# A change to a kernel

A Trainium2 kernel in Tile for eight cores. Each change is traced through the code before it is run; then its result is given, and at the end why.

## The inputs

From the reference program:

~~~python
D_MODEL = 1024
BATCH = 1
SEQ = 1024
DEPTH = 2
DEC_BATCH = 1
DEC_SEQ = 512
PAST_LEN = 128
GRID_W = 64
Q_BLOCK = 128
EPS = 1e-6
ROPE_THETA = 10000.0
NEG_INF = -1e30
A_HEADS = 8
A_HEAD_DIM = 64
DILATED_CONFIGS = ((128, 1), (512, 4), (2048, 16))
MLA_HEADS = 8
MLA_Q_RANK = 256
MLA_KV_RANK = 128
MLA_NOPE_DIM = 64
MLA_ROPE_DIM = 32
MLA_V_DIM = 64
C_HEADS = 16
C_KV_HEADS = 4
C_HEAD_DIM = 64
A_WIDTH = A_HEADS * A_HEAD_DIM
B_WIDTH = MLA_HEADS * MLA_V_DIM
AB_WIDTH = A_WIDTH + B_WIDTH
SPLIT_AB = list(np.cumsum([A_WIDTH, A_WIDTH, A_WIDTH, MLA_Q_RANK, MLA_KV_RANK, MLA_ROPE_DIM]))
IN_AB = 3 * A_WIDTH + MLA_Q_RANK + MLA_KV_RANK + MLA_ROPE_DIM + AB_WIDTH
C_WIDTH = C_HEADS * C_HEAD_DIM
C_KV_WIDTH = C_KV_HEADS * C_HEAD_DIM
SPLIT_C = list(np.cumsum([C_WIDTH, C_KV_WIDTH, C_KV_WIDTH]))
IN_C = C_WIDTH + 2 * C_KV_WIDTH + C_WIDTH
N_EVEN_LAYERS = (DEPTH + 1) // 2
N_ODD_LAYERS = DEPTH // 2
kernel_name = "hybrid_dilated_mla_axial_gqa_encoder"
def setup_float32(seed: int = 0) -> dict:
    key = jax.random.key(0)
    ks = jax.random.split(key, 16)
    def w(k, shape, fan_in):
        return jax.random.normal(k, shape, jnp.float32) * (fan_in ** -0.5)
    def gain(k, shape):
        return 1.0 + 0.05 * jax.random.normal(k, shape, jnp.float32)
    return {
        "x_prompt": jax.random.normal(ks[0], (BATCH, SEQ, D_MODEL), jnp.float32),
        "x_sample": jax.random.normal(ks[1], (DEC_BATCH, DEC_SEQ, D_MODEL), jnp.float32),
        "norm_pre": gain(ks[2], (DEPTH, D_MODEL)),
        "norm_post": gain(ks[3], (DEPTH, D_MODEL)),
        "w_in_ab": w(ks[4], (N_EVEN_LAYERS, D_MODEL, IN_AB), D_MODEL),
        "mla_q_norm": gain(ks[5], (N_EVEN_LAYERS, MLA_Q_RANK)),
        "w_uq": w(ks[6], (N_EVEN_LAYERS, MLA_Q_RANK, MLA_HEADS * (MLA_NOPE_DIM + MLA_ROPE_DIM)), MLA_Q_RANK),
        "mla_kv_norm": gain(ks[7], (N_EVEN_LAYERS, MLA_KV_RANK)),
        "w_ukv": w(ks[8], (N_EVEN_LAYERS, MLA_KV_RANK, MLA_HEADS * (MLA_NOPE_DIM + MLA_V_DIM)), MLA_KV_RANK),
        "w_out_ab": w(ks[9], (N_EVEN_LAYERS, AB_WIDTH, D_MODEL), AB_WIDTH),
        "w_in_c": w(ks[10], (N_ODD_LAYERS, D_MODEL, IN_C), D_MODEL),
        "c_q_norm": gain(ks[11], (N_ODD_LAYERS, C_HEAD_DIM)),
        "c_k_norm": gain(ks[12], (N_ODD_LAYERS, C_HEAD_DIM)),
        "w_out_c": w(ks[13], (N_ODD_LAYERS, C_WIDTH, D_MODEL), C_WIDTH),
    }
def setup_float32(seed=0):
    import zlib
    import numpy as np
    out = dict(_drawn_inputs(seed))
    spreads = {}
    factors = {'mla_q_norm': 3.33}
    for name, (base, spread) in spreads.items():
        noise = np.random.default_rng([zlib.crc32(name.encode()), seed]).standard_normal(out[name].shape)
        drawn = base * np.exp(spread * noise) if base else spread * noise
        out[name] = __import__('jax').numpy.asarray(drawn.astype(out[name].dtype))
    for name, factor in factors.items():
        out[name] = (out[name] * factor).astype(out[name].dtype)
    return out
def setup_inputs():
    return {k: jnp.asarray(v).astype(jnp.bfloat16) for k, v in setup_float32(0).items()}
~~~

## The kernel

This version passes the check below. Parts that the changes do not touch are left out, as marked.

~~~python
import contextlib
import numpy as np
import concourse.bass as bass
import concourse.tile as tile
from concourse import mybir
F32, BF16, F16, I32 = mybir.dt.float32, mybir.dt.bfloat16, mybir.dt.float16, mybir.dt.int32
AF = mybir.ActivationFunctionType
ALU = mybir.AluOpType
AX = mybir.AxisListType
GROUPS = [list(range(8))]
EPS = 1e-6
SHARD = ("core_a", "core_b", "hbm")
TOK = ((0, 128), (128, 64))
WARM = 10
def input_shard_spec():
    return {
        "x_prompt": (None, SHARD, None),
        "x_sample": (None, SHARD, None),
    }
def _tables():
    fr = 10000.0 ** (-np.arange(16) / 16.0)
    rope = np.zeros((8, 128, 576), np.float32)
# ... lines 23 to 40 left out
        cs, sn = np.cos(ang), np.sin(ang)
# ... lines 42 to 44 left out
        ks = (64 * (p // 16) + p % 16)[:, None] + 16 * np.arange(4)[None]
        ds = ks[:, :, None] - (64 * c + np.arange(64))[None, None]
        d = np.abs(np.concatenate([dp.reshape(128, 1024), ds.reshape(128, 256)], 1))
        mult = (d <= 64).astype(int) + ((d % 4 == 0) & (d <= 256)) + (d % 16 == 0)
# ... lines 49 to 52 left out
class Net:
    def __init__(self, tc, ins, outs, safe):
        self.tc, self.nc, self.ins, self.outs, self.safe = tc, tc.nc, ins, outs, safe
        self.n = 0
        self.par = 0
    def nm(self, s):
        self.n += 1
        return f"{'f' if self.safe else 'k'}{s}_{self.n}"
    def sb(self, shape, dt, tag, bufs=1):
        return self.pool.tile(shape, dt, name=self.nm(tag), tag=tag, bufs=bufs)
    def pb(self, shape=(128, 512), dt=F32):
        return self.psum.tile(list(shape), dt, name=self.nm("b"), tag="b", bufs=4)
    def ps(self):
        return self.psum.tile([128, 1024], F32, name=self.nm("s"), tag="s", bufs=2)
    def acopy(self, out, in_, scale=None):
        if scale is None:
            self.nc.scalar.copy(out, in_)
        else:
            self.nc.scalar.activation(out, in_, AF.Copy, scale=scale)
    def vcopy(self, out, in_, scale=None):
        if scale is None:
            self.nc.vector.tensor_copy(out, in_)
        else:
            self.nc.vector.tensor_scalar(out, in_, scale, None, op0=ALU.mult)
    def filler(self, n):
        z = self.ps()
        for i in range(2 * n):
            self.mm(z[:, 0:256], self.zlhs, self.zrhs)
    def mm(self, out, lhsT, rhs, start=True, stop=True):
        self.nc.tensor.matmul(out, lhsT=lhsT, rhs=rhs, start=start, stop=stop)
    def rstd(self, ms, n, eps=EPS):
        nc = self.nc
        rows = ms.shape[0]
        t = self.sb([rows, n], F32, f"rs_t{n}", 2)
        r = self.sb([rows, n], F32, f"rs_r{n}", 4)
        nc.vector.tensor_scalar(t[:], ms, eps, None, op0=ALU.add)
        nc.gpsimd.tensor_tensor(out=r[:], in0=t[:], in1=self.neghalf[:rows, :n], op=ALU.pow)
        return r
    def regroup(self, out, in_):
        self.nc.gpsimd.tensor_copy(
            out.rearrange("p j (r i) -> p j r i", r=8), in_.rearrange("p r (j i) -> p j r i", j=4)
        )
    @contextlib.contextmanager
    def exchange(self, outs, stream=None):
        with self.tc.collective(
            replica_groups=GROUPS, shared_outs=outs, sems=len(outs), stream=self.nm(stream) if stream else None
        ) as cc:
            i = iter(range(len(outs)))
            def send(out, in_, pattern="R p f -> S p R f"):
                k = next(i)
                inc = cc.remote_dma_broadcast_einops(out, in_, remote_sem=cc.sems[k], repeat=pattern)
                sent = cc.last_trigger
                cc.wait_inc(cc.sems[k], inc, acquire=[out])
                return sent
            yield send
    def after(self, dma, trigger):
        self.tc.add_manual_dep(
            dma.ins, trigger.ins.name,
            mybir.DependencyInfo(mybir.DependencyClass.Sync, mybir.DependencyReason.DATA), reason="send first",
        )
    def expo(self, S, groups, nk, nq, scale=1.0, bias=None):
        nc = self.nc
        P = self.sb([128, 1024], BF16, "P", 3 if self.safe else 4)
        if not self.safe:
            if bias is None:
                nc.scalar.activation(P[:], S[:], AF.Exp, scale=scale)
            else:
                h, o, w, zc = bias
                nc.scalar.activation(P[:], S[:], AF.Exp, scale=scale, accum_out=self.zraw[:, zc : zc + 1])
                pv = P[:].rearrange("p (g k) -> p g k", g=groups)
                nc.vector.tensor_tensor(out=pv, in0=pv, in1=self.E[:, h : h + groups, o : o + w], op=ALU.mult)
            return P
        sb = self.sb([128, 1024], F32, "safe_s", 1)
        nc.vector.tensor_scalar(sb[:], S[:], scale, None, op0=ALU.mult)
        if bias is not None:
            h, o, w, zc = bias
            for g in range(groups):
                b = self.sb([128, 1024], F32, "safe_b", 1)
                nc.vector.scalar_tensor_tensor(
                    b[:, :w], in0=self.dist[:, 0, o : o + w], scalar=float(2.0 ** -(h + g + 1)),
                    in1=self.dist[:, 2, o : o + w], op0=ALU.mult, op1=ALU.add,
                )
                v = sb[:, g * w : (g + 1) * w]
                nc.vector.tensor_tensor(out=v, in0=v, in1=b[:, :w], op=ALU.add)
        for g in range(groups):
            v = sb[:, g * nk * nq : (g + 1) * nk * nq].rearrange("p (k q) -> p k q", k=nk)
# ... lines 139 to 146 left out
            mb = self.pb()
            nc.tensor.matmul(mb[:, :nq], lhsT=self.ones32[:nq, :], rhs=dg[:], start=True, stop=True)
            mbs = self.sb([128, nq], F32, "safe_mb", 1)
            nc.vector.tensor_copy(mbs[:], mb[:, :nq])
# ... lines 151 to 153 left out
        nc.scalar.activation(P[:], sb[:], AF.Exp)
        return P
    def normalize(self, o, z, out, zsave=None, gate=None):
        nc = self.nc
        rows, h = z.shape[0], z.shape[1]
        rz = self.sb([rows, h], F32, "rz", 4)
        nc.vector.reciprocal(rz[:], z)
        if gate is not None:
            nc.vector.tensor_scalar(rz[:], rz[:], gate[0], None, op0=ALU.mult)
        nc.vector.tensor_tensor(
            out=out, in0=o, in1=rz[:].unsqueeze(2).to_broadcast([rows, h, 64]), op=ALU.mult
        )
        if gate is not None:
            nc.vector.tensor_tensor(out=out, in0=out, in1=gate[1], op=ALU.mult)
        if zsave is not None:
            nc.vector.tensor_copy(zsave, z)
    def attend(self, units, hooks={}):
        wait = []
        for u, (score, ex, weighted) in enumerate(units):
            S = self.ps()
            score(S)
            P = self.expo(S, **ex)
            if u in hooks:
                hooks[u]()
            wait.append((weighted, P))
            if len(wait) > 2:
                f, p = wait.pop(0)
                f(p)
        for f, p in wait:
            f(p)
    def prompt_units(self, heads, kT, q, v, dst, scale, zs, bias=False, gate=None):
        st = {}
        def unit(i, h):
            def score(S):
                for R in range(8):
                    self.mm(S[:, R * 128 : R * 128 + 128], kT(h, R), q(h))
            def weighted(P):
                if i == 0:
                    st["o"] = self.pb((128, len(heads), 65))
                o = st["o"]
                for R in range(8):
                    self.mm(o[:, i, :], P[:, R * 128 : R * 128 + 128], v(h, R), R == 0, R == 7)
                if i == len(heads) - 1:
                    self.normalize(o[:, :, 0:64], o[:, :, 64], dst, zs, gate)
            ex = dict(groups=1, nk=8, nq=128, scale=scale, bias=(h, 0, 1024, h) if bias else None)
            return score, ex, weighted
        return [unit(i, h) for i, h in enumerate(heads)]
    def sample_unit(self, heads, kT, q, v, dst, scale, zs, bias=None, gate=None):
        def score(S):
            for i, h in enumerate(heads):
                for j in range(4):
                    self.mm(S[:, (i * 4 + j) * 64 : (i * 4 + j) * 64 + 64], kT(h, j), q(h))
        def weighted(P):
            o = self.pb((128, 4, 65))
            for i, h in enumerate(heads):
                for j in range(4):
                    self.mm(o[:64, i, :], P[:, (i * 4 + j) * 64 : (i * 4 + j) * 64 + 64], v(h, j), j == 0, j == 3)
            self.normalize(o[:64, :, 0:64], o[:64, :, 64], dst, zs, gate)
        ex = dict(groups=4, nk=4, nq=64, scale=scale, bias=bias and (heads[0], 1024, 256, bias))
        return score, ex, weighted
    def out_mm(self, yT, w, t, halves=(0, 1), wide=True, ks=range(8), ys=None):
        o, n = TOK[t]
        if ys is None:
            s = self.ps() if wide else None
            ys = [s[:, half * 512 : half * 512 + 512] if wide else self.pb()[:] for half in halves]
        for y, half in zip(ys, halves):
            for k in ks:
                self.mm(y[:n, :], yT[:, k, o : o + n], w[:, k, half * 512 : half * 512 + 512], k == 0, k == 7)
        return ys
    def out_norm(self, ys, gpost, xs, t, msx=None, mid=None):
        nc = self.nc
        n = TOK[t][1]
        ss = self.sb([n, 2], F32, f"oss{t}")
        tts = []
        for half in range(2):
            jk = self.sb([128, 512], BF16, "jk")
            nc.scalar.activation(
                jk[:n, :], ys[half][:n, :], AF.Square, scale=1024.0 ** -0.5, accum_out=ss[:, half : half + 1]
            )
            tt = self.sb([128, 512], BF16, "th", 2)
            nc.vector.tensor_tensor(
                out=tt[:n, :], in0=ys[half][:n, :], in1=gpost[:n, half * 512 : half * 512 + 512], op=ALU.mult
            )
            tts.append(tt)
        ms = self.sb([n, 1], F32, f"oms{t}")
        nc.vector.scalar_tensor_tensor(ms[:], in0=ss[:, 0:1], scalar=EPS, in1=ss[:, 1:2], op0=ALU.add, op1=ALU.add)
        r = self.sb([n, 1], F32, f"orr{t}")
        nc.gpsimd.tensor_tensor(out=r[:], in0=ms[:], in1=self.neghalf[:n, 0:1], op=ALU.pow)
        if mid is not None:
            mid()
        for half in range(2):
            cs = slice(half * 512, half * 512 + 512)
            nc.vector.scalar_tensor_tensor(
                xs[t][:, cs], in0=tts[half][:n, :], scalar=r[:, 0:1], in1=xs[t][:, cs], op0=ALU.mult, op1=ALU.add
            )
            if msx is not None:
                jk = self.sb([128, 512], BF16, "jk")
                nc.scalar.activation(
                    jk[:n, :], xs[t][:, cs], AF.Square, scale=1024.0 ** -0.5, accum_out=msx[:, half : half + 1]
                )
    def run(self, tabs, flag_out=None):
        engines = {
            mybir.EngineType.PE, mybir.EngineType.Activation, mybir.EngineType.DVE, mybir.EngineType.Pool,
            mybir.EngineType.SP,
        }
        with self.tc.manual_schedule(engines=engines):
            self.body(tabs, flag_out)
    def body(self, tabs, flag_out):
        nc, tc, ins = self.nc, self.tc, self.ins
        rope_d, dist_d = tabs
        sb, mm = self.sb, self.mm
        wab, wc = ins["w_in_ab"][0], ins["w_in_c"][0]
        xs = [sb([128, 1024], BF16, "xp"), sb([64, 1024], BF16, "xs")]
        nc.sync.dma_start(out=xs[0][:], in_=ins["x_prompt"][0])
        nc.sync.dma_start(out=xs[1][:], in_=ins["x_sample"][0])
        def wslab(w, ap, c0, c1, after=None):
            d = nc.sync.dma_start(out=w, in_=ap.rearrange("(k p) c -> p k c", p=128)[:, :, c0:c1])
            if after is not None:
                self.after(d, after)
        def gload(eng, dst, src):
            eng.dma_start(out=dst, in_=src.rearrange("(k p) -> p k", p=128), allow_slow_non_contiguous=True)
        gcol = sb([128, 4, 8], BF16, "gcol")
        warm = sb([128, 1], F32, "warm")
# ... lines 277 to 285 left out
        pid = nc.sync.partition_id()
        rope = sb([128, 576], F32, "rope")
        nc.sync.dma_start(out=rope[:], in_=rope_d[bass.ds(pid, 1)].rearrange("c p f -> p (c f)"))
        self.dist = sb([128, 3, 1280], F16, "dist") if self.safe else sb([128, 2, 1280], F16, "gMk")
        nd = 3 if self.safe else 2
# ... lines 291 to 345 left out
        for t, (o, n) in enumerate(TOK):
            ss = sb([n, 1], F32, f"hss{t}")
            h = sb([n, 1024], BF16, f"xn{t}")
            nc.scalar.activation(h[:], xs[t][:], AF.Square, scale=1024.0 ** -0.5, accum_out=ss[:])
            rr.append(self.rstd(ss[:], 1))
            xn.append(h)
        nc.gpsimd.memset(wgk[:, :, 64:128], 0.0)
        nc.scalar.copy(gc32[:, 2, 0:3], gcol[:, 2, 0:3])
        self.acopy(wgk[:, :, 0:64], wukv[:, :, 0:64], gc32[:, 2, 2:3])
        self.acopy(wg[:], wukv[:, :, 64:128], gc32[:, 2, 2:3])
        tps = []
        for t, (o, n) in enumerate(TOK):
# ... lines 358 to 364 left out
        def bias_exp(*hs):
            for h in hs:
                if not self.safe:
                    nc.scalar.activation(self.E[:, h, :], self.dist[:, 0, :], AF.Exp, scale=float(2.0 ** -(h + 1)))
        def bias_mult(*hs):
            for h in hs:
                if not self.safe:
                    nc.vector.tensor_tensor(out=self.E[:, h, :], in0=self.E[:, h, :], in1=self.dist[:, 1, :], op=ALU.mult)
# ... lines 373 to 383 left out
        cqT = sb([128, 2, 192], BF16, "cqT")
        def ka_pair(m, cp):
            kp = self.pb((128, 2, 192))
            for i in range(2):
                for k in range(8):
                    mm(kp[:, i, :], w_ka[:, k, (m + i) * 128 : (m + i + 1) * 128], hT[:, k, :], k == 0, k == 7)
            cp(sendK[:, m * 192 : (m + 2) * 192], kp[:].rearrange("p a b -> p (a b)"))
# ... lines 391 to 394 left out
            jk = sb([128, 512], BF16, "jk")
# ... lines 396 to 417 left out
        def uq_columns(k):
            for d0, s0, n in ((0, 0, 96), (96, 80, 16), (112, 64, 16)):
                self.vcopy(wuqx[:, k, :, d0 : d0 + n], wuqh[:, k, :, s0 : s0 + n], gc32[:, 2, k : k + 1])
# ... lines 421 to 435 left out
        with self.exchange([gR[64:128], gMvf, gMkf, gK[:], gVs[:]]) as send:
# ... lines 437 to 451 left out
            for m in range(0, 8, 2):
# ... lines 453 to 456 left out
                nc.vector.tensor_tensor(
                    out=qmT[:, m : m + 2, :], in0=qp[:], in1=rope[:, 384:576].unsqueeze(1).to_broadcast([128, 2, 192]),
                    op=ALU.mult,
                )
            ka_pair(2, self.acopy)
            bias_exp(3, 4)
            for t, (o, n) in enumerate(TOK):
                vp = self.pb()
                for k in range(8):
                    mm(vp[:n, :], hT[:, k, o : o + n], w_va[:, k, :], k == 0, k == 7)
                dst = sendKv if t == 0 else sendVs[:, 8:16]
                self.acopy(dst[:, :, 0:64], vp[:n, :].rearrange("p (h c) -> p h c", h=8))
            send(gK[:], sendK[:])
            send(
                gVs[:], sendVs[:].rearrange("p h c -> p (h c)").rearrange_multi_partition("(j p) f -> j p f", j=4),
                "R j p f -> S (R p) j f",
            )
        bias_exp(5, 6, 7)
        for R in range(8):
# ... lines 476 to 479 left out
        wslab(w_gate[:], wab, 1952, 2976, sentK)
        w_o0 = sb([128, 8, 1024], BF16, "w16")
        wslab(w_o0[:], ins["w_out_ab"][0], 0, 1024)
        w_kv1 = sb([128, 8, 512], BF16, "w8")
        wslab(w_kv1[:], wc, 1024, 1536)
        gpost = []
        for l in range(2):
            gpost.append(sb([128, 1024], BF16, f"gpost{l}"))
            nc.sync.dma_start(out=gpost[l][:], in_=ins["norm_post"][l].partition_broadcast(128))
        gload(nc.sync, gcol[:, 1, :], ins["norm_pre"][1])
        gqk = sb([128, 2, 64], BF16, "gqk")
# ... lines 491 to 498 left out
        O = [sb([128, 1024], BF16, "xn0"), sb([64, 1024], BF16, "xn1")]
        yT = sb([128, 8, 192], BF16, "sendM")
        gT = sb([128, 8, 192], BF16, "gT")
        mla_scale = 96.0 ** -0.5
        def Oh(t, c0):
            return O[t][:, c0 : c0 + 256].rearrange("p (h c) -> p h c", h=4)
        def qa_pair(m):
            qp = self.pb((128, 2, 192))
            for i in range(2):
                for k in range(8):
                    mm(qp[:, i, :], w_qa[:, k, (m + i) * 128 : (m + i + 1) * 128], hT[:, k, :], k == 0, k == 7)
            v = qTp[:].rearrange("p (m two) q -> p m two q", two=2)
            self.vcopy(v[0:64, m : m + 2, 0, :], qp[0:64], scale=0.125)
            self.vcopy(v[64:128, m : m + 2, 1, :], qp[64:128], scale=0.125)
        def gate_pair(c):
            g = self.pb((128, 2, 192))
            for i in range(2):
                for k in range(8):
                    mm(g[:, i, :], w_gate[:, k, (c + i) * 128 : (c + i + 1) * 128], hT[:, k, :], k == 0, k == 7)
            th = sb([128, 2, 192], F32, "th", 2)[:]
            nc.scalar.activation(th, g[:], AF.Tanh, scale=0.5)
            nc.vector.scalar_tensor_tensor(gT[:, c : c + 2, :], in0=th, scalar=1.0, in1=g[:], op0=ALU.add, op1=ALU.mult)
        heads = [list(range(4 * hg, 4 * hg + 4)) for hg in range(2)]
        units = []
        for hg in range(2):
            units += self.prompt_units(
                heads[hg], lambda h, R: gMk[:, R, h, 0:128], lambda h: qmT[:, h, 0:128],
                lambda h, R: gMv[:, R, h, :], Oh(0, 512 + hg * 256), mla_scale, zall[:, 0, 4 * hg : 4 * hg + 4],
            )
        for hg in range(2):
            units.append(self.sample_unit(
                heads[hg], lambda h, j: gMs[:, h, j, :], lambda h: qmT[:, h, 128:192],
                lambda h, j: gVs[:, j, h * 65 : h * 65 + 65], Oh(1, 512 + hg * 256), mla_scale,
                zall[:64, 1, 4 * hg : 4 * hg + 4],
            ))
        late = []
        for hg in range(2):
            late.append(self.sample_unit(
                heads[hg], lambda h, j: gKk[:, h // 2, j, :], lambda h: qTp[:, h, 128:192],
                lambda h, j: gVs[:, j, 520 + h * 65 : 585 + h * 65], Oh(1, hg * 256), 1.0,
                zall[:64, 1, 8 + 4 * hg : 12 + 4 * hg], bias=8 + hg,
            ))
        for hg in range(2):
            units += self.prompt_units(
                heads[hg], lambda h, R: gK[:, R, (h // 2) * 192 : (h // 2) * 192 + 128], lambda h: qTp[:, h, 0:128],
                lambda h, R: gK[:, R, 768 + h * 65 : 833 + h * 65], Oh(0, hg * 256), 1.0,
                zall[:, 0, 8 + 4 * hg : 12 + 4 * hg], bias=True,
            )
            if hg == 0:
                units += late
        def gated(t, kk):
            o, n = TOK[t]
            tp = self.pb((128, 4, 128), BF16)
            for k in range(4):
                nc.tensor.transpose(tp[:, k, :n], O[t][:, (kk + k) * 128 : (kk + k + 1) * 128], ident[:n, :n])
            nc.vector.scalar_tensor_tensor(
                yT[:, kk : kk + 4, o : o + n], in0=tp[:, :, :n], scalar=0.5, in1=gT[:, kk : kk + 4, o : o + n],
                op0=ALU.mult, op1=ALU.mult,
            )
        hooks = {
            4: lambda: qa_pair(0), 6: lambda: qa_pair(2), 17: lambda: gate_pair(4),
            18: lambda: (gate_pair(6), gated(0, 4), gated(1, 4)), 19: lambda: gate_pair(0),
        }
        self.attend(units, hooks)
        gate_pair(2)
        w_qg = sb([128, 2, 8, 1024], BF16, "gM")
        w_q1, w_gate1 = w_qg[:, 0], w_qg[:, 1]
        wslab(w_q1, wc, 0, 1024)
        wslab(w_gate1, wc, 1536, 2560)
        w_o1 = sb([128, 8, 1024], BF16, "w16" if self.safe else "wE")
        wslab(w_o1[:], ins["w_out_c"][0], 0, 1024)
        x1 = xs
        hT1 = sb([128, 8, 192], BF16, "hT")
        rx, rh = {}, {}
        def transposed(t):
            o, n = TOK[t]
            for kk in range(0, 8, 4):
                tp = self.pb((128, 4, 128), BF16)
                for k in range(4):
                    nc.tensor.transpose(tp[:, k, :n], x1[t][:, (kk + k) * 128 : (kk + k + 1) * 128], ident[:n, :n])
                nc.vector.tensor_tensor(
                    out=hT1[:, kk : kk + 4, o : o + n], in0=tp[:, :, :n],
                    in1=gcol[:, 1, kk : kk + 4].unsqueeze(2).to_broadcast([128, 4, n]), op=ALU.mult,
                )
        def row_scale(t, msx):
            n = TOK[t][1]
            m = sb([n, 1], F32, f"mx{t}")
            nc.vector.scalar_tensor_tensor(m[:], in0=msx[:, 0:1], scalar=EPS, in1=msx[:, 1:2], op0=ALU.add, op1=ALU.add)
            r = sb([n, 1], F32, f"rx{t}")
            nc.gpsimd.tensor_tensor(out=r[:], in0=m[:], in1=self.neghalf[:n, 0:1], op=ALU.pow)
            h = sb([n, 1], F32, f"rh{t}")
            nc.vector.tensor_scalar(h[:], r[:], 0.5, None, op0=ALU.mult)
            rx[t], rh[t] = r, h
        def qk_rope(x, n, H, t, w, out):
            W = H * 64
            self.par = 1 - self.par
            xv = sb([128, 512], F16, ("wuq", "gR")[self.par])
            nc.scalar.activation(xv[:n, :W], x, AF.Copy, scale=rx[t][:, 0:1])
            sq = sb([128, 512], F16, "wgk")
            ms = sb([128, 8], F32, "qms", 2)
            nc.scalar.activation(sq[:n, :W], xv[:n, :W], AF.Square, scale=0.125)
            t1 = sb([128, 512], F16, ("wg", "qt1")[self.par])
            t2 = sb([128, 512], F16, "sendMv")
            nc.vector.tensor_tensor(
                out=t1[:n, :W].rearrange("p (h d) -> p h d", h=H), in0=xv[:n, :W].rearrange("p (h d) -> p h d", h=H),
                in1=AB[:n, t, w, 0, :].unsqueeze(1).to_broadcast([n, H, 64]), op=ALU.mult,
            )
            nc.vector.tensor_reduce(ms[:n, :H], sq[:n, :W].rearrange("p (h d) -> p h d", h=H), axis=AX.X, op=ALU.add)
            r = self.rstd(ms[:n, :H], H)
            xr = xv[:n, :W].rearrange("p (h a b j) -> p h a b j", h=H, a=2, b=2)
            tv = t2[:n, :W].rearrange("p (h a b j) -> p h a b j", h=H, a=2, b=2)
            bv = AB[:n, t, w, 1, :].rearrange("p (a b j) -> p a b j", a=2, b=2)
            for b in range(2):
                nc.vector.tensor_tensor(
                    out=tv[:, :, :, b, :], in0=xr[:, :, :, 1 - b, :],
                    in1=bv[:, :, b, :].unsqueeze(1).to_broadcast([n, H, 2, 16]), op=ALU.mult,
                )
            nc.vector.tensor_tensor(out=t1[:n, :W], in0=t1[:n, :W], in1=t2[:n, :W], op=ALU.add)
            def scaled():
                if H == 4:
                    ov, iv = out.rearrange("p (h d) -> p h d", h=H), t1[:n, :W].rearrange("p (h d) -> p h d", h=H)
                    rv = r[:n, :H].unsqueeze(2).to_broadcast([n, H, 64])
                else:
                    ov = out.rearrange("p (i two d) -> p two i d", two=2, i=4)
                    iv = t1[:n, :].rearrange("p (two i d) -> p two i d", two=2, i=4)
                    rv = r[:n, :].rearrange("p (two i) -> p two i", two=2).unsqueeze(3).to_broadcast([n, 2, 4, 64])
                nc.vector.tensor_tensor(out=ov, in0=iv, in1=rv, op=ALU.mult)
            return scaled
        AB = sb([128, 2, 2, 2, 64], F16, "wukv")
        for t in range(2):
            for w in range(2):
                g = gqk[:, w, :]
                ro = rope[:, 192 * t : 192 * t + 192]
                nc.gpsimd.tensor_tensor(out=AB[:, t, w, 0, :], in0=ro[:, 64:128], in1=g, op=ALU.mult)
                gs = g.rearrange("p (a b j) -> p a b j", a=2, b=2)
                sv = ro[:, 128:192].rearrange("p (a b j) -> p a b j", a=2, b=2)
                dv = AB[:, t, w, 1, :].rearrange("p (a b j) -> p a b j", a=2, b=2)
                for b in range(2):
                    nc.gpsimd.tensor_tensor(out=dv[:, :, b, :], in0=sv[:, :, b, :], in1=gs[:, :, 1 - b, :], op=ALU.mult)
        send1 = sb([128, 648], BF16, "sendK")
        send1s = sb([64, 4, 65], BF16, "sendVs")
        nc.gpsimd.memset(send1[:, 256:520], 1.0)
        nc.gpsimd.memset(send1s[:], 1.0)
        kvs = {}
        def kv_mm(t):
            o, n = TOK[t]
            kp = self.pb()
            for k in range(8):
                mm(kp[:n, :], hT1[:, k, o : o + n], w_kv1[:, k, :], k == 0, k == 7)
            kvs[t] = kp
        def kv_post(t):
            o, n = TOK[t]
            kp = kvs[t]
            dst = send1[:, 256:516].rearrange("p (h c) -> p h c", h=4) if t == 0 else send1s[:]
            kk = sb([n, 256], BF16, f"latn{t}")
            fin = qk_rope(kp[:n, 0:256], n, 4, t, 1, kk[:])
            self.acopy(dst[:, :, 0:64], kp[:n, 256:512].rearrange("p (h c) -> p h c", h=4), rx[t][:, 0:1])
            return kk, fin
        def k_send(t, kk):
            o, n = TOK[t]
            tp = self.pb((128, 2, 128), BF16)
            for m in range(2):
                nc.tensor.transpose(tp[:, m, :n], kk[:, m * 128 : m * 128 + 128], ident[:n, :n])
            c = (0, 520)[t]
            nc.vector.tensor_copy(send1[:, c : c + 2 * n].rearrange("p (m q) -> p m q", m=2), tp[:, :, :n])
        g1all = sb([128, 5184], BF16, "gK")
        g1 = g1all[:, 0:4160].rearrange("p (r c) -> p r c", r=8)
        g1sk = g1all[:, 4160:5184].rearrange("p (r c) -> p r c", r=8)
        g1s = sb([128, 4, 260], BF16, "gVs")
        qT1 = sb([128, 2, 2, 4, 192], BF16, "gMk")
        nc.gpsimd.memset(qT1[:], 0.0)
        qq = [sb([128, 1024], BF16, "xn0"), sb([64, 1024], BF16, "xn1")]
        sg = [sb([128, 1024], BF16, "qmT"), sb([64, 1024], BF16, "qTp")]
        qps = {}
        def q_mm(half, t):
            o, n = TOK[t]
            qp = self.pb()
            for k in range(8):
                mm(qp[:n, :], hT1[:, k, o : o + n], w_q1[:, k, half * 512 : half * 512 + 512], k == 0, k == 7)
            qps[half, t] = qp
        def q_post(half, t):
            n = TOK[t][1]
            return qk_rope(qps[half, t][:n, :], n, 8, t, 0, qq[t][:, half * 512 : half * 512 + 512])
        def q_turn(half, t):
            o, n = TOK[t]
            tp = self.pb((128, 4, 128), BF16)
            qv = qq[t][:].rearrange("p (m i e) -> p m i e", m=2, i=4)
            for i in range(4):
                nc.tensor.transpose(tp[:, i, :n], qv[:, half, i, :], ident[:n, :n])
            self.acopy(qT1[0:64, half, 0, :, o : o + n], tp[0:64, :, :n])
            self.vcopy(qT1[64:128, half, 1, :, o : o + n], tp[64:128, :, :n])
        def gate1(t, half):
            o, n = TOK[t]
            cs = slice(half * 512, half * 512 + 512)
            g = self.pb()
            for k in range(8):
                mm(g[:n, :], hT1[:, k, o : o + n], w_gate1[:, k, cs], k == 0, k == 7)
            th = sb([128, 512], F32, "wuqx")
            nc.scalar.activation(th[:n, :], g[:n, :], AF.Tanh, scale=rh[t][:, 0:1])
            nc.vector.scalar_tensor_tensor(sg[t][:, cs], in0=th[:n, :], scalar=1.0, in1=g[:n, :], op0=ALU.add, op1=ALU.mult)
        msx = [sb([n, 2], F32, f"msx{t}") for t, (o, n) in enumerate(TOK)]
        ys = {}
        gated(0, 0)
        ys[0] = self.out_mm(yT, w_o0, 0)
        gated(1, 0)
        def layer0_ok():
            a = sb([128, 32], F32, "oka")
            b = sb([128, 10], F32, "okb")
            mn = sb([128, 2], F32, "okm")
            zf = zall[:].rearrange("p a b -> p (a b)")
            nc.vector.tensor_scalar(a[:], zf, 1e-6, None, op0=ALU.is_ge)
            nc.vector.scalar_tensor_tensor(a[:], in0=zf, scalar=1e30, in1=a[:], op0=ALU.is_le, op1=ALU.mult)
            nc.vector.tensor_scalar(b[:], self.zraw[:], 1e24, None, op0=ALU.is_le)
            nc.vector.tensor_reduce(mn[:, 0:1], a[:], axis=AX.X, op=ALU.min)
            nc.vector.tensor_reduce(mn[:, 1:2], b[:], axis=AX.X, op=ALU.min)
            nc.vector.tensor_tensor(out=send1[:, 516:517], in0=mn[:, 0:1], in1=mn[:, 1:2], op=ALU.mult)
        layer0_ok()
        self.out_norm(ys[0], gpost[0], xs, 0, msx[0])
        ys[1] = self.out_mm(yT, w_o0, 1)
        transposed(0)
        row_scale(0, msx[0])
        kv_mm(0)
        self.out_norm(ys[1], gpost[0], xs, 1, msx[1])
        k0, fin0 = kv_post(0)
        q_mm(0, 0)
        transposed(1)
        row_scale(1, msx[1])
        fin0()
        with self.exchange([g1, g1sk, g1s[:]]) as send:
            k_send(0, k0)
            send(g1, send1[:, 0:520])
            q_mm(1, 0)
            f00 = q_post(0, 0)
            kv_mm(1)
            f10 = q_post(1, 0)
            f00()
            q_turn(0, 0)
            k1, fin1 = kv_post(1)
            f10()
            gate1(0, 0)
            q_turn(1, 0)
            fin1()
            k_send(1, k1)
            send(g1sk, send1[:, 520:648])
            send(
                g1s[:], send1s[:].rearrange("p h c -> p (h c)").rearrange_multi_partition("(j p) f -> j p f", j=4),
                "R j p f -> S (R p) j f",
            )
        gate1(0, 1)
        q_mm(0, 1)
        g1k = sb([128, 2, 4, 128], BF16, "gT")
        q1s = {}
        def q_sample(half):
            q1s[half] = q_post(half, 1)
        def g1k_regroup():
            for a in range(2):
                self.regroup(g1k[:, a], g1sk[:, :, a * 64 : a * 64 + 64])
        O1 = [sb([128, 1024], BF16, "xn0"), sb([64, 1024], BF16, "xn1")]
        yT1 = sb([128, 8, 192], BF16, "sendM")
        gout = sb([128, 2, 8, 1024], BF16, "gM")
        gop, gos = gout[:, 0], gout[0:64, 1]
        def Og(x, t, g):
            return x[t][:, g * 256 : g * 256 + 256].rearrange("p (h c) -> p h c", h=4)
        def p_units(g):
            return self.prompt_units(
                list(range(4)), lambda i, R: g1[:, R, (g // 2) * 128 : (g // 2) * 128 + 128],
                lambda i: qT1[:, g // 2, g % 2, i, 0:128], lambda i, R: g1[:, R, 256 + g * 65 : 321 + g * 65],
                Og(O1, 0, g), 0.125, None, gate=(rh[0][:, 0:1], Og(sg, 0, g)),
            )
        def s_unit(g):
            return self.sample_unit(
                list(range(4)), lambda i, j: g1k[:, g // 2, j, :], lambda i: qT1[:, g // 2, g % 2, i, 128:192],
                lambda i, j: g1s[:, j, g * 65 : g * 65 + 65],
                Og(O1, 1, g), 0.125, None, gate=(rh[1][:, 0:1], Og(sg, 1, g)),
            )
        def turn(t, kk, n_k, cp):
            o, n = TOK[t]
            tp = self.pb((128, 4, 128), BF16)
            for k in range(n_k):
                nc.tensor.transpose(tp[:, k, :n], O1[t][:, (kk + k) * 128 : (kk + k + 1) * 128], ident[:n, :n])
            cp(yT1[:, kk : kk + n_k, o : o + n], tp[:, :n_k, :n])
        x2 = x1
        def sample_out():
            self.out_norm(ys[1], gpost[1], x2, 1)
            with self.exchange([gos], "e") as send:
                send(gos, x2[1][:])
            nc.sync.dma_start(out=self.outs[1][0].rearrange("(r p) d -> p r d", r=8), in_=gos)
        def sample_mm(half):
            ys[1] = (ys[1] if half else []) + self.out_mm(yT1, w_o1, 1, (half,), False)
        def prompt_mm(ks, first=False):
            ys[0] = self.out_mm(yT1, w_o1, 0, (0, 1), False, ks, None if first else ys[0])
        units = p_units(0) + p_units(1) + [s_unit(g) for g in range(4)] + p_units(2) + p_units(3)
        hooks = {
            0: lambda: q_sample(0), 1: lambda: q_mm(1, 1), 2: lambda: (q1s[0](), q_sample(1)), 3: lambda: q_turn(0, 1),
            4: lambda: (q1s[1](), g1k_regroup()), 5: lambda: q_turn(1, 1),
            6: lambda: gate1(1, 0), 9: lambda: gate1(1, 1),
            13: lambda: turn(1, 0, 4, self.vcopy), 14: lambda: turn(1, 4, 4, self.vcopy),
            15: lambda: sample_mm(0), 16: lambda: sample_mm(1), 17: lambda: sample_out(),
            18: lambda: turn(0, 0, 4, self.vcopy), 19: lambda: prompt_mm(range(4), True),
        }
        self.attend(units, hooks)
        turn(0, 4, 2, self.vcopy)
        prompt_mm(range(4, 6))
        turn(0, 6, 2, self.vcopy)
        if flag_out is not None:
            okc = sb([128, 1], BF16, "okc")
            nc.vector.tensor_reduce(okc[:], g1[:, :, 516], axis=AX.X, op=ALU.min)
            mx = sb([1, 2], F32, "mx")
            for w in range(2):
                nc.vector.tensor_reduce(mx[:, w : w + 1], gqk[0:1, w, :], axis=AX.X, op=ALU.max, apply_absolute_value=True)
            pr = sb([1, 1], F32, "pr")
            nc.vector.tensor_tensor(out=pr[:], in0=mx[:, 0:1], in1=mx[:, 1:2], op=ALU.mult)
            ok1 = sb([1, 1], F32, "ok1")
            nc.vector.tensor_scalar(ok1[:], pr[:], 8.0, 60.0, op0=ALU.mult, op1=ALU.is_le)
        prompt_mm(range(6, 8))
        self.out_norm(ys[0], gpost[1], x2, 0)
        with self.exchange([gop], "f") as send:
            send(gop, x2[0][:])
        nc.sync.dma_start(out=self.outs[0][0].rearrange("(r p) d -> p r d", r=8), in_=gop)
        if flag_out is not None:
            cnt = self.pb()
            mm(cnt[0:1, 0:1], okc[:], self.ones[:])
            ok2 = sb([1, 1], F32, "ok2")
            nc.vector.scalar_tensor_tensor(ok2[:], in0=cnt[0:1, 0:1], scalar=127.5, in1=ok1[:], op0=ALU.is_ge, op1=ALU.mult)
            nc.vector.tensor_scalar(flag_out, ok2[:], 0.5, None, op0=ALU.is_lt)
def kernel(tc, ins, outs):
    nc = tc.nc
    rope, dist = _tables()
    tabs = (nc.inline_tensor(rope, name="rope_tab"), nc.inline_tensor(dist, name="dist_tab"))
    with tc.sbuf_pool(name="flagp", bufs=1) as fp:
        flag = fp.tile([1, 1], I32, name="flag")
        net = Net(tc, ins, outs, False)
        with tc.sbuf_pool(name="sb", bufs=1) as net.pool, tc.psum_pool(name="ps", bufs=1) as net.psum:
            net.run(tabs, flag[:])
        rv = nc.values_load(flag[0:1, 0:1], min_val=0, max_val=1)
        with tc.If(rv != 0):
            net = Net(tc, ins, outs, True)
            with tc.sbuf_pool(name="sb2", bufs=1) as net.pool, tc.psum_pool(name="ps2", bufs=1) as net.psum:
                net.run(tabs)
~~~

## The check

Each version is built for the chip and then run in the instruction-level simulator with its race detector on. The run must end, and the outputs must be finite and agree with the reference within bounds. A version can fail by a data race, a semaphore race, a deadlock, NaN or inf, wrong values, a read of memory that it has not written, or a refusal by the build. The simulator fills memory that was never written with NaN and refuses most reads of bytes that still belong to an earlier tile. Tile gives a tile its slot at its first write; tiles of one tag take their slots in the order in which the code first writes them, while other ready work may be reordered; a deadlock over slots is found when the kernel is built.

## Change 1, to the kernel above

~~~diff
--- before.py
+++ after.py
@@ -211,16 +211,16 @@
             self.normalize(o[:64, :, 0:64], o[:64, :, 64], dst, zs, gate)
         ex = dict(groups=4, nk=4, nq=64, scale=scale, bias=bias and (heads[0], 1024, 256, bias))
         return score, ex, weighted
-    def out_mm(self, yT, w, t, halves=(0, 1), wide=True, ks=range(8), ys=None):
+    def out_mm(self, yT, w, t, halves=(0, 1), wide=True, ks=range(8), ys=None, ends=(0, 7)):
         o, n = TOK[t]
         if ys is None:
             s = self.ps() if wide else None
             ys = [s[:, half * 512 : half * 512 + 512] if wide else self.pb()[:] for half in halves]
         for y, half in zip(ys, halves):
             for k in ks:
-                self.mm(y[:n, :], yT[:, k, o : o + n], w[:, k, half * 512 : half * 512 + 512], k == 0, k == 7)
+                self.mm(y[:n, :], yT[:, k, o : o + n], w[:, k, half * 512 : half * 512 + 512], k == ends[0], k == ends[1])
         return ys
-    def out_norm(self, ys, gpost, xs, t, msx=None, mid=None):
+    def out_norm(self, ys, gpost, xs, t, msx=None):
         nc = self.nc
         n = TOK[t][1]
         ss = self.sb([n, 2], F32, f"oss{t}")
@@ -239,18 +239,18 @@
         nc.vector.scalar_tensor_tensor(ms[:], in0=ss[:, 0:1], scalar=EPS, in1=ss[:, 1:2], op0=ALU.add, op1=ALU.add)
         r = self.sb([n, 1], F32, f"orr{t}")
         nc.gpsimd.tensor_tensor(out=r[:], in0=ms[:], in1=self.neghalf[:n, 0:1], op=ALU.pow)
-        if mid is not None:
-            mid()
-        for half in range(2):
-            cs = slice(half * 512, half * 512 + 512)
-            nc.vector.scalar_tensor_tensor(
-                xs[t][:, cs], in0=tts[half][:n, :], scalar=r[:, 0:1], in1=xs[t][:, cs], op0=ALU.mult, op1=ALU.add
-            )
-            if msx is not None:
-                jk = self.sb([128, 512], BF16, "jk")
-                nc.scalar.activation(
-                    jk[:n, :], xs[t][:, cs], AF.Square, scale=1024.0 ** -0.5, accum_out=msx[:, half : half + 1]
+        def add():
+            for half in range(2):
+                cs = slice(half * 512, half * 512 + 512)
+                nc.vector.scalar_tensor_tensor(
+                    xs[t][:, cs], in0=tts[half][:n, :], scalar=r[:, 0:1], in1=xs[t][:, cs], op0=ALU.mult, op1=ALU.add
                 )
+                if msx is not None:
+                    jk = self.sb([128, 512], BF16, "jk")
+                    nc.scalar.activation(
+                        jk[:n, :], xs[t][:, cs], AF.Square, scale=1024.0 ** -0.5, accum_out=msx[:, half : half + 1]
+                    )
+        return add
     def run(self, tabs, flag_out=None):
         engines = {
             mybir.EngineType.PE, mybir.EngineType.Activation, mybir.EngineType.DVE, mybir.EngineType.Pool,
@@ -557,10 +557,9 @@
             )
         hooks = {
             4: lambda: qa_pair(0), 6: lambda: qa_pair(2), 17: lambda: gate_pair(4),
-            18: lambda: (gate_pair(6), gated(0, 4), gated(1, 4)), 19: lambda: gate_pair(0),
+            18: lambda: (gate_pair(6), gated(0, 4), gated(1, 4)), 19: lambda: (gate_pair(0), gate_pair(2), gated(1, 0)),
         }
         self.attend(units, hooks)
-        gate_pair(2)
         w_qg = sb([128, 2, 8, 1024], BF16, "gM")
         w_q1, w_gate1 = w_qg[:, 0], w_qg[:, 1]
         wslab(w_q1, wc, 0, 1024)
@@ -654,13 +653,13 @@
             fin = qk_rope(kp[:n, 0:256], n, 4, t, 1, kk[:])
             self.acopy(dst[:, :, 0:64], kp[:n, 256:512].rearrange("p (h c) -> p h c", h=4), rx[t][:, 0:1])
             return kk, fin
-        def k_send(t, kk):
+        def k_send(t, kk, cp):
             o, n = TOK[t]
             tp = self.pb((128, 2, 128), BF16)
             for m in range(2):
                 nc.tensor.transpose(tp[:, m, :n], kk[:, m * 128 : m * 128 + 128], ident[:n, :n])
             c = (0, 520)[t]
-            nc.vector.tensor_copy(send1[:, c : c + 2 * n].rearrange("p (m q) -> p m q", m=2), tp[:, :, :n])
+            return lambda: cp(send1[:, c : c + 2 * n].rearrange("p (m q) -> p m q", m=2), tp[:, :, :n])
         g1all = sb([128, 5184], BF16, "gK")
         g1 = g1all[:, 0:4160].rearrange("p (r c) -> p r c", r=8)
         g1sk = g1all[:, 4160:5184].rearrange("p (r c) -> p r c", r=8)
@@ -698,9 +697,19 @@
             nc.vector.scalar_tensor_tensor(sg[t][:, cs], in0=th[:n, :], scalar=1.0, in1=g[:n, :], op0=ALU.add, op1=ALU.mult)
         msx = [sb([n, 2], F32, f"msx{t}") for t, (o, n) in enumerate(TOK)]
         ys = {}
+        ys[0] = self.out_mm(yT, w_o0, 0, (0, 1), False, range(4, 8), None, (4, 3))
         gated(0, 0)
-        ys[0] = self.out_mm(yT, w_o0, 0)
-        gated(1, 0)
+        self.out_mm(yT, w_o0, 0, (0, 1), False, range(4), ys[0], (4, 3))
+        add0 = self.out_norm(ys[0], gpost[0], xs, 0, msx[0])
+        ys[1] = self.out_mm(yT, w_o0, 1)
+        add0()
+        transposed(0)
+        row_scale(0, msx[0])
+        add1 = self.out_norm(ys[1], gpost[0], xs, 1, msx[1])
+        kv_mm(0)
+        k0, fin0 = kv_post(0)
+        q_mm(0, 0)
+        fin0()
         def layer0_ok():
             a = sb([128, 32], F32, "oka")
             b = sb([128, 10], F32, "okb")
@@ -713,47 +722,35 @@
             nc.vector.tensor_reduce(mn[:, 1:2], b[:], axis=AX.X, op=ALU.min)
             nc.vector.tensor_tensor(out=send1[:, 516:517], in0=mn[:, 0:1], in1=mn[:, 1:2], op=ALU.mult)
         layer0_ok()
-        self.out_norm(ys[0], gpost[0], xs, 0, msx[0])
-        ys[1] = self.out_mm(yT, w_o0, 1)
-        transposed(0)
-        row_scale(0, msx[0])
-        kv_mm(0)
-        self.out_norm(ys[1], gpost[0], xs, 1, msx[1])
-        k0, fin0 = kv_post(0)
-        q_mm(0, 0)
+        kc = k_send(0, k0, self.acopy)
+        f00 = q_post(0, 0)
+        kc()
+        with self.exchange([g1]) as send:
+            send(g1, send1[:, 0:520])
+        gate1(0, 0)
+        f00()
+        add1()
+        q_turn(0, 0)
         transposed(1)
         row_scale(1, msx[1])
-        fin0()
-        with self.exchange([g1, g1sk, g1s[:]]) as send:
-            k_send(0, k0)
-            send(g1, send1[:, 0:520])
-            q_mm(1, 0)
-            f00 = q_post(0, 0)
-            kv_mm(1)
-            f10 = q_post(1, 0)
-            f00()
-            q_turn(0, 0)
-            k1, fin1 = kv_post(1)
-            f10()
-            gate1(0, 0)
-            q_turn(1, 0)
-            fin1()
-            k_send(1, k1)
-            send(g1sk, send1[:, 520:648])
-            send(
-                g1s[:], send1s[:].rearrange("p h c -> p (h c)").rearrange_multi_partition("(j p) f -> j p f", j=4),
-                "R j p f -> S (R p) j f",
-            )
-        gate1(0, 1)
-        q_mm(0, 1)
+        kv_mm(1)
+        k1, fin1 = kv_post(1)
         g1k = sb([128, 2, 4, 128], BF16, "gT")
-        q1s = {}
-        def q_sample(half):
-            q1s[half] = q_post(half, 1)
+        fq = {}
+        def sample_k():
+            k_send(1, k1, self.vcopy)()
+            with self.exchange([g1sk, g1s[:]], "s") as send:
+                send(g1sk, send1[:, 520:648])
+                send(
+                    g1s[:], send1s[:].rearrange("p h c -> p (h c)").rearrange_multi_partition("(j p) f -> j p f", j=4),
+                    "R j p f -> S (R p) j f",
+                )
+        def q_norm(half, t):
+            fq[half, t] = q_post(half, t)
         def g1k_regroup():
             for a in range(2):
                 self.regroup(g1k[:, a], g1sk[:, :, a * 64 : a * 64 + 64])
-        O1 = [sb([128, 1024], BF16, "xn0"), sb([64, 1024], BF16, "xn1")]
+        O1 = [sb([128, 1024], BF16, "rope"), sb([64, 1024], BF16, "xn1")]
         yT1 = sb([128, 8, 192], BF16, "sendM")
         gout = sb([128, 2, 8, 1024], BF16, "gM")
         gop, gos = gout[:, 0], gout[0:64, 1]
@@ -778,8 +775,10 @@
                 nc.tensor.transpose(tp[:, k, :n], O1[t][:, (kk + k) * 128 : (kk + k + 1) * 128], ident[:n, :n])
             cp(yT1[:, kk : kk + n_k, o : o + n], tp[:, :n_k, :n])
         x2 = x1
+        def sample_norm():
+            fq["s"] = self.out_norm(ys[1], gpost[1], x2, 1)
         def sample_out():
-            self.out_norm(ys[1], gpost[1], x2, 1)
+            fq["s"]()
             with self.exchange([gos], "e") as send:
                 send(gos, x2[1][:])
             nc.sync.dma_start(out=self.outs[1][0].rearrange("(r p) d -> p r d", r=8), in_=gos)
@@ -789,12 +788,14 @@
             ys[0] = self.out_mm(yT1, w_o1, 0, (0, 1), False, ks, None if first else ys[0])
         units = p_units(0) + p_units(1) + [s_unit(g) for g in range(4)] + p_units(2) + p_units(3)
         hooks = {
-            0: lambda: q_sample(0), 1: lambda: q_mm(1, 1), 2: lambda: (q1s[0](), q_sample(1)), 3: lambda: q_turn(0, 1),
-            4: lambda: (q1s[1](), g1k_regroup()), 5: lambda: q_turn(1, 1),
-            6: lambda: gate1(1, 0), 9: lambda: gate1(1, 1),
+            0: lambda: (q_mm(0, 1), fin1()), 1: lambda: (sample_k(), q_norm(0, 1)), 2: lambda: q_mm(1, 1),
+            3: lambda: (fq[0, 1](), q_turn(0, 1), q_norm(1, 1)), 4: lambda: (q_mm(1, 0), g1k_regroup()),
+            5: lambda: (fq[1, 1](), q_turn(1, 1)), 6: lambda: (q_norm(1, 0), gate1(1, 0)),
+            7: lambda: fq[1, 0](), 8: lambda: q_turn(1, 0), 9: lambda: gate1(1, 1), 10: lambda: gate1(0, 1),
+            12: lambda: turn(0, 0, 4, self.vcopy),
             13: lambda: turn(1, 0, 4, self.vcopy), 14: lambda: turn(1, 4, 4, self.vcopy),
-            15: lambda: sample_mm(0), 16: lambda: sample_mm(1), 17: lambda: sample_out(),
-            18: lambda: turn(0, 0, 4, self.vcopy), 19: lambda: prompt_mm(range(4), True),
+            15: lambda: sample_mm(0), 16: lambda: sample_mm(1), 17: lambda: sample_norm(), 18: lambda: sample_out(),
+            19: lambda: prompt_mm(range(4), True),
         }
         self.attend(units, hooks)
         turn(0, 4, 2, self.vcopy)
@@ -811,7 +812,7 @@
             ok1 = sb([1, 1], F32, "ok1")
             nc.vector.tensor_scalar(ok1[:], pr[:], 8.0, 60.0, op0=ALU.mult, op1=ALU.is_le)
         prompt_mm(range(6, 8))
-        self.out_norm(ys[0], gpost[1], x2, 0)
+        self.out_norm(ys[0], gpost[1], x2, 0)()
         with self.exchange([gop], "f") as send:
             send(gop, x2[0][:])
         nc.sync.dma_start(out=self.outs[0][0].rearrange("(r p) d -> p r d", r=8), in_=gop)
~~~

### Trace

1. The hunks in order.
 - `out_mm` gains `ends=(0, 7)`; the start and stop flags become `k == ends[0]` and `k == ends[1]`.
 - `out_norm` loses `mid` and returns a closure `add` holding the residual update; `tts` (tag "th", 2 bufs), `r` and `jk` are touched.
 - Hook 19 of layer 0 gains `gate_pair(2)` and `gated(1, 0)` (tags "b", "th"; gT, yT).
 - `k_send` takes `cp` and returns a lambda for the copy.
 - Layer 0 output: `ys[0]` is accumulated in two calls on two "b" banks; `add0`, `add1` and `layer0_ok` move.
 - One exchange of three outputs becomes `[g1]` and, on stream "s", `[g1sk, g1s]`.
 - `O1[0]` moves from tag "xn0" to "rope".
 - Layer 1 hooks are rescheduled; `sample_norm` is split from `sample_out`; the last `out_norm` is called with `()`.

2. Flags. Does each accumulation start and stop exactly once? First call: ks 4,5,6,7 with `ends` (4,3). k=4 has start; no k equals 3, so no stop. Second call: ks 0..3 on the same `ys[0]`; k=4 is absent, so no start, and k=3 stops. Between them `gated(0, 0)` transposes into another "b" tile. The Trainium skill's PSUM page says a `first_mm` clears bits over a whole bank × quadrants, so another bank leaves the two open sums alone. The halves are separate `self.pb()[:]` tiles of 512 fp32, one bank each. Other callers keep (0,7): `prompt_mm` runs 0..3, 4..5, 6..7, starting at 0 and stopping at 7. Sums are complete.

3. Inputs of the early half. Is `yT[:, 4:8, 0:128]` written before the first call? Hook 18 runs `gated(0, 4)`, after `gate_pair(4)` at 17 and `gate_pair(6)`. Layer 0 has 8 + 2 + 4 + 2 + 4 = 20 units; the late sample units are 14 and 15. At u the loop pops unit u-2 after the hook, so hook 19 follows the weighting of unit 16. `gated(1, 0)` reads `O[1][:, 0:512]`, finished by units 14 and 15 at u=16 and u=17, and `gT[:, 0:4]`, written by the two gate pairs just ahead of it in the tuple. `gated(0, 0)` stays after `attend`, when units 16–19 have normalised. Nothing is read unwritten.

4. Closures of `out_norm`. Each call puts two tiles in "th", which has 2 bufs. Could a third "th" tile come before an `add`? Order: `add0 = ...`, `out_mm`, `add0()`, then `add1 = ...`. Between `add1`'s creation and its call come `kv_mm`, `kv_post`, `q_mm`, `layer0_ok`, `k_send`, `q_post`, the exchange and `gate1(0, 0)`. `gate1` names its variable `th`, but the tag is "wuqx". So no third tile. The sample pair is made at hook 17 and consumed at hook 18; the final call is immediate. All four returned closures are run, and `transposed(1)` and `row_scale(1, msx[1])` follow `add1()`, which writes both x1[1] and msx[1].

5. `qk_rope` slots. Does a deferred `scaled` hold `t1` past the next tile of its tag? `par` toggles 1,0,1,0,1,0 over six calls:
 - `kv_post(0)`: "qt1", `fin0` before the next call.
 - `q_post(0, 0)`: "wg", `f00` after `gate1(0, 0)`.
 - `kv_post(1)`: "qt1", `fin1` at hook 0.
 - `q_norm(0, 1)` hook 1: "wg", after `f00`; consumed at hook 3.
 - `q_norm(1, 1)` hook 3: "qt1", after `fin1`; consumed at hook 5.
 - `q_norm(1, 0)` hook 6: "wg", after hook 3; consumed at hook 7.
 No tile of a tag is first written before its predecessor's last read. The `r` tiles have 4 bufs.

6. "b" banks, 4 in all. After layer 0: ys[0] holds two, `gated(0, 0)` one: three. Then the pair is freed by `out_norm`. `k_send(0)` holds one until `kc()`, while `q_mm(0, 0)` holds another until `q_post(0, 0)`: two. In layer 1, `o` of units 0–3 is taken at u=2 and freed at u=5. `q_mm(1, 1)` is taken at hook 2 and read at hook 3, with `q_turn(0, 1)` between: three live. `q_mm(1, 0)` is held from hook 4 to hook 6, across `q_turn(1, 1)` and `o`: three. At the middle, hooks 8, 9 and 10 each take one short tile beside at most one `o`. Hook 15 and 16 take two sample tiles beside the `o` of units 12–15: three, freed at 17. Hook 19 takes two beside the `o` of 16–19: three; by `turn(0, 4, 2)` that `o` is normalised. In the safe pass `expo` adds `mb` tiles one after another, each copied out to `mbs`; the fourth slot serves. At layer 0's hook 19, `o` plus three short tiles is also within four.

7. `O1` slots. Why could "xn0" fail, and does "rope" work? `q_turn(1, 0)` reads `qq[0]` at hook 8, while `O1[0]` is first written at u=5 by unit 3's normalise. In "xn0" that would wait on a later read; in "rope" it does not. The rope tile is 576 × 4 = 2304 bytes and O1[0] needs 1024 × 2 = 2048. The last printed reads of `rope` are the AB products, ahead of `attend`. `O1[1]` stays in "xn1": `qq[1]` is last read by `q_turn(1, 1)` at hook 5, and the first sample normalise is at u=10. No cycle.

8. Layer 1 readers against the new hooks.
 - Units 0–7 need `qT1` half 0, prompt: `q_turn(0, 0)` before `attend`.
 - Units 8, 9 need half 0, sample: hook 3. Units 10, 11 need half 1, sample: hook 5.
 - Units 12–19 need half 1, prompt: hook 8.
 - Gates: `gate1(0, 0)` before; `gate1(1, 0)` at 6 and `gate1(1, 1)` at 9 against normalises at u=10 and u=12; `gate1(0, 1)` at 10 against u=17.
 - `turn(0, 0, 4)` at hook 12 reads columns 0:512, finished at u=9. `turn(1, 0, 4)` at 13 needs units 8, 9 (u=11); `turn(1, 4, 4)` at 14 needs units 10, 11 (u=13).
 - `qps` keys: (0,1) at hooks 0→1, (1,1) at 2→3, (1,0) at 4→6.
 Each producer precedes its reader.

9. The send side. `send(g1, send1[:, 0:520])` needs K in 0:256 (`kc()`), V in 256:516 (`kv_post(0)`), ones from the memset, and column 516 from `layer0_ok`. All four come before it. `fin0()` fills `k0` ahead of `k_send(0)`'s transposes; `fin1()` at hook 0 is ahead of `sample_k` at hook 1. `kc` is a ScalarE copy from PSUM to SBUF, and the Trainium skill's PSUM page allows ScalarE reads of PSUM at any dtype. While the first send may still read 0:520, `k_send(1)` writes 520:648: disjoint bytes.

10. The split exchange. `g1` and `g1sk` are views of one tile, columns 0:4160 and 4160:5184, so arrivals do not overlap. Each send has its own `cc.sems[k]`, with `wait_inc(..., acquire=[out])`. Could a core wait before sending what a peer needs? Every core issues its g1 send before any read of g1, and the data of the sample send are only local K and V. `g1k_regroup` at hook 4 follows the wait for g1sk traced at hook 1, and its result is read at u=8. g1k in "gT" follows the last `gated`. `gos` and `gop` are already two views of one tile sent on two streams; `gos` opens at hook 18, after w_qg's last reader, `gate1(0, 1)` at hook 10. What the builder does with one more stream is not shown; no printed line makes two increments share a wait.

11. Forecast. No fault was found. The riskiest new access is the late read of `qq[0]` by `q_turn(1, 0)` while O1 is being filled; `sb([128, 1024], BF16, "rope")` closes it. The remaining doubt is the extra collective stream. The version should build, end and agree with the reference.

Verdict before the run: it passes the check (chance of passing: 83 in 100).

### Result

The version passed the check.

## Why change 1 passed

A near version deadlocked:

~~~text
concourse.bass_interp.DeadlockException: Deadlock detected!
Tile kxn0_243_1377 (needed by I-1572, InstTensorTensor from kernel.py::163) is waiting for a slot of tag 'xn0' of pool 'sb' (bufs=1); all of that tag's slots are held by kxn0_171_1138.
If the tiles on a line above must be live at the same time, raise bufs= for their tag or give some of them another tag.
Core 0, ins I-1573, InstTensorTensor from kernel.py::167 deadlocked waiting for instruction I-1572, InstTensorTensor from kernel.py::163 to complete in instruction I-1573
[cut]
~~~

From that version to this one:

~~~diff
--- before.py
+++ after.py
@@ -212,5 +212,5 @@
         ex = dict(groups=4, nk=4, nq=64, scale=scale, bias=bias and (heads[0], 1024, 256, bias))
         return score, ex, weighted
-    def out_mm(self, yT, w, t, halves=(0, 1), wide=True, ks=range(8), ys=None):
+    def out_mm(self, yT, w, t, halves=(0, 1), wide=True, ks=range(8), ys=None, ends=(0, 7)):
         o, n = TOK[t]
         if ys is None:
@@ -219,5 +219,5 @@
         for y, half in zip(ys, halves):
             for k in ks:
-                self.mm(y[:n, :], yT[:, k, o : o + n], w[:, k, half * 512 : half * 512 + 512], k == 0, k == 7)
+                self.mm(y[:n, :], yT[:, k, o : o + n], w[:, k, half * 512 : half * 512 + 512], k == ends[0], k == ends[1])
         return ys
     def out_norm(self, ys, gpost, xs, t, msx=None):
@@ -698,7 +698,7 @@
         msx = [sb([n, 2], F32, f"msx{t}") for t, (o, n) in enumerate(TOK)]
         ys = {}
-        ys[0] = self.out_mm(yT, w_o0, 0, (0, 1), False, range(4, 8))
+        ys[0] = self.out_mm(yT, w_o0, 0, (0, 1), False, range(4, 8), None, (4, 3))
         gated(0, 0)
-        self.out_mm(yT, w_o0, 0, (0, 1), False, range(4), ys[0])
+        self.out_mm(yT, w_o0, 0, (0, 1), False, range(4), ys[0], (4, 3))
         add0 = self.out_norm(ys[0], gpost[0], xs, 0, msx[0])
         ys[1] = self.out_mm(yT, w_o0, 1)
@@ -751,5 +751,5 @@
             for a in range(2):
                 self.regroup(g1k[:, a], g1sk[:, :, a * 64 : a * 64 + 64])
-        O1 = [sb([128, 1024], BF16, "xn0"), sb([64, 1024], BF16, "xn1")]
+        O1 = [sb([128, 1024], BF16, "rope"), sb([64, 1024], BF16, "xn1")]
         yT1 = sb([128, 8, 192], BF16, "sendM")
         gout = sb([128, 2, 8, 1024], BF16, "gM")
~~~

The easiest place to break was the new `O1[0]`. The new hooks run `fq[1, 0]()` (a write into `qq[0]`) at hook 7 and `q_turn(1, 0)` (its last read) at hook 8, but unit 3, popped at u=5, makes the first write of `O1[0]` in `normalize`. `O1 = [sb([128, 1024], BF16, "rope"), ...` gives that tile another slot. The last printed reads of `rope` are the AB products before `attend`, and 2048 bytes fit in its 2304.

The near version has `sb([128, 1024], BF16, "xn0")`, the tag of `qq[0]`, with one slot. Its message says `kxn0_243_1377`, needed by I-1572, waits while `kxn0_171_1138` holds the slot. By the printed line count, line 163 (I-1572) is the normalise multiply and line 167 (I-1573) the gate multiply, which only layer 1 has. So the waiting tile is `O1[0]`, and the holder is `qq[0]`, the tile of that tag written before it. The holder's remaining write and read lie behind that multiply in the code's order, and `manual_schedule` in `run` keeps each engine to that order, so the wait closes on itself. The one-slot limit and the held slot come from the message; the order comes from the code. The other differing lines, the `ends` flags, hold no slot: without them the start at `k == 0` in the second `out_mm` call would overwrite the sum over 4 to 7, a separate fault that the message does not report.

The kernel before the change also had "xn0" there. `f10()` and `q_turn(1, 0)` then ran inside the exchange, before `attend`, so the slot was free. The deadlock was found at build, so nothing reached a chip.

The trace in hindsight. The forecast was right. Step 7 decided it: `O1[0]` is first written at u=5, `q_turn(1, 0)` reads `qq[0]` at hook 8, and the "rope" tag parts them; the near version's message bears this out. It mentions only the late read; the write by `fq[1, 0]()` at hook 7 belongs to the same cycle. The counts hold on recount: 20 units in each layer, 4 "b" slots with at most four counted live (four at layer 0's hook 19 and with the safe pass's `mb`, otherwise three), the alternating tags of step 5, and 2304 against 2048 bytes. Step 6 touches `expo`, part of which is left out. The pass settles step 10's open point about the extra stream in the simulator; it settles nothing about the chip.

To carry over. When a hook schedule moves a tile's last write or read later, compare that hook with the first write of the next tile of the same one-slot tag, counting the units still waiting in the pipeline.
